# A change to a kernel

A Trainium2 kernel in Tile. Each change is traced through the code before it is run; then its result is given, and at the end why.

## The inputs

From the reference program:

~~~python
D_MODEL = 1024
BATCH = 1
SEQ = 256
DEPTH = 2
CHUNK = 64
Q_BLOCK = 128
N_A_LAYERS = DEPTH // 2
N_B_LAYERS = DEPTH - N_A_LAYERS
SSM_GROUP = 16
SSM_GROUPS = D_MODEL // SSM_GROUP
SSM_STATE = 64
DT_MIN = 0.001
DT_MAX = 0.1
N_HEADS = 16
QK_NOPE_DIM = 64
QK_ROPE_DIM = 32
V_HEAD_DIM = 64
Q_LORA_RANK = 256
KV_LORA_RANK = 256
ROPE_THETA = 10000.0
ATTN_SCALE = 1.0 / math.sqrt(QK_NOPE_DIM + QK_ROPE_DIM)
D_FF = ((8 * D_MODEL + 3 * 256 - 1) // (3 * 256)) * 256
EPS = 1e-6
HEAD_DIM = 64
MEM_LEN = 256
MEM_HEADS = 4
MEM_W = MEM_HEADS * HEAD_DIM
MIX_W = D_MODEL
BR_W = MIX_W - MEM_W
A_HEADS = BR_W // HEAD_DIM
B_HEADS = BR_W // (2 * HEAD_DIM)
LORA_W = 64
LORA_A = 64
N_A = DEPTH // 2
N_B = DEPTH - N_A
A_SHIFT = 3 * BR_W + LORA_W + LORA_A
A_IN = A_SHIFT + BR_W + 2 * MEM_W
B_IN = 2 * BR_W + 2 * MEM_W
NORM_EPS = 1e-6
LNX_EPS = 64e-5
_drawn_inputs = setup_inputs
def setup_inputs(seed=0):
    out = dict(first_inputs(seed))
    for name, value in second_inputs(seed + 1).items():
        if name != "x":
            out[name + "_2"] = value
    return out
def setup_inputs(seed=0):
    import zlib
    import numpy as np
    out = dict(_drawn_inputs(seed))
    spreads = {}
    factors = {'norm1_g': 7.839,
     'norm2_g': 2.709,
     's5_lam_re': 200.0,
     's5_b_glu': 8.0,
     'kv_ada_b': 3.423,
     'kv_norm_g': 8.0,
     'kv_a_norm_g': 8.0,
     'k_nope_norm_g': 8.0,
     'k_rope_norm_g': 8.0,
     'mla_q_norm_g': 8.0,
     'mla_q_nope_norm_g': 8.0,
     'mla_q_rope_norm_g': 8.0,
     'mem_norm_2': 8.0,
     'a_lnx_b_2': 22.008,
     'b_lam_k1_2': 25.53,
     'post_norm_2': 2.799,
     'a_w2_2': 8.0,
     'a_a0_2': 8.0,
     'a_a2_2': 3.308,
     'a_k_k_2': 8.0,
     'a_k_a_2': 8.0,
     'a_r_k_2': 2.908,
     'a_lnx_w_2': 8.0,
     'kv_norm_2': 8.0,
     'b_lam_q2_2': 2.921,
     'b_lam_k2_2': 32.109,
     'b_subln_2': 22.161}
    for name, (base, spread) in spreads.items():
        noise = np.random.default_rng([zlib.crc32(name.encode()), seed]).standard_normal(out[name].shape)
        drawn = base * np.exp(spread * noise) if base else spread * noise
        out[name] = __import__('jax').numpy.asarray(drawn.astype(out[name].dtype))
    for name, factor in factors.items():
        out[name] = (out[name] * factor).astype(out[name].dtype)
    return out
~~~

## The kernel

This version passes the check below. Parts that the changes do not touch are left out, as marked.

~~~python
import itertools
import math
from contextlib import ExitStack
import numpy as np
import concourse.bass as bass
import concourse.tile as tile
from concourse import mybir
F32 = mybir.dt.float32
F32R = mybir.dt.float32r
I32 = mybir.dt.int32
AF = mybir.ActivationFunctionType
ALU = mybir.AluOpType
AX = mybir.AxisListType
D, T, FF = 1024, 256, 2816
# ... lines 15 to 22 left out
def _blocks(w, order=None):
    kb, ob = w.shape[0] // 128, w.shape[1] // 128
    b = w.reshape(kb, 128, ob, 128).transpose(2, 0, 1, 3)
    if order is not None:
# ... lines 27 to 32 left out
def _kblocks(w, order=None):
    b = w.reshape(w.shape[0] // 128, 128, w.shape[1] // 128, 128)
    if order is not None:
# ... lines 36 to 38 left out
def _rowsets(w):
    n = w.shape[1] // WT
# ... lines 41 to 63 left out
def _consts():
    P = np.arange(128)
    f = np.float32
    c = {}
    c["ident"] = np.eye(128, dtype=f)
    c["ones"] = np.ones((128, 128), f)
    c["m4"] = (P[:, None] % 32 == P[None] % 32).astype(f)
    c["bo"] = (P[:, None] // 64 == P[None] // 64).astype(f)
    c["bom"] = c["bo"] / f(64)
    c["shift"] = (P[:, None] + 112 == np.arange(240)[None]).astype(f)
    d16 = np.zeros((128, 16), f)
    d16[P, P % 16] = 1
    c["d16"] = d16
    s, t = P[:, None] % 64, np.arange(64)[None]
    c["tri"] = np.concatenate([(s < t), (s <= t)], 1).astype(f)
# ... lines 79 to 85 stand in the diff
    dist = np.abs(q[..., None] - k).astype(f)
    dist[(k[None, None] // 64) > (q[..., None] // 64)] = 1e30
    c["dist"] = dist.reshape(128, 512)
    kp, qp = np.zeros((128, 2, 2), f), np.zeros((128, 2, 2), f)
    for b in range(2):
        kp[64:, b, b] = -1e30
        qp[:64, b, b] = 1
    c["kpad"] = kp.reshape(128, 4)
    c["qpad"] = qp.reshape(128, 4)
# ... lines 95 to 101 stand in the diff
    x = i["x"][0]
    a["xs"] = x.reshape(32, 8, 4, 16, 16)[:, ::-1].transpose(2, 0, 3, 1, 4).reshape(128, WT)
    a["xT"] = x.T.reshape(8, 128, T).transpose(1, 0, 2).reshape(128, WT)
    a["memT"] = i["mem_2"][0].T.reshape(8, 128, T).transpose(1, 0, 2).reshape(128, WT)
    ada, adb = i["ada_w"], i["ada_b"]
    w = ada[0][:, :2048].reshape(8, 128, 2, 4, 256).transpose(0, 1, 3, 2, 4)
    a["adaH"] = w.reshape(8, 128, WT)
    a["ada0"] = _rowsets(ada[0][:, 2048:])
# ... lines 110 to 122 left out
    a["cols"] = np.concatenate([col(np.ascontiguousarray(cols[n]).reshape(-1)) for n, _ in _col_specs()], 1)
    inv = (1.0 / (np.float32(10000.0) ** (np.arange(0, 32, 2, dtype=np.float32) / np.float32(32)))).astype(np.float32)
# ... lines 125 to 127 left out
    a["rows"] = np.tile(np.concatenate([rows[n] for n, _ in _row_specs()])[None], (128, 1))
    a["pos"] = i["positions"][0].reshape(2, 128).T
    st = lambda v: v.reshape((4, 2, 8) + v.shape[1:])
    lay = lambda v: st(v).transpose(1, 3, 2, 0).reshape(128, 32)
    ldt = np.broadcast_to(i["s5_log_dt"][0][:, None], (64, 64))
    a["s5v"] = np.concatenate([lay(i["s5_lam_re"][0]), lay(i["s5_lam_im"][0]), lay(ldt)], 1)
    lay3 = lambda v: st(v).transpose(1, 3, 2, 0, 4).reshape(128, 512)
# ... lines 135 to 137 left out
    dm = np.zeros((16, 64, 16), np.float32)
    dm[np.arange(16), :, np.arange(16)] = d.T
    a["s5d"] = dm.reshape(16, 1024)
# ... lines 141 to 169 left out
class _W:
    def __init__(self, pool, bufs):
        self.pool, self.bufs = pool, bufs
    def tile(self, shape, dt, **kw):
        return self.pool.tile(shape, dt, bufs=self.bufs, **kw)
class _Flow:
    HOP = .2
    def __init__(self):
        self.t, self.at, self.strands = 0.0, {}, []
        self.busy = {"A": [], "V": [], "G": []}
    def post(self, name, wait=0.0):
        self.at[name] = self.t + wait
    def add(self, rank, steps):
        self.strands.append([rank, self.t, (), steps])
        self.strands.sort(key=lambda s: s[0])
# ... lines 185 to 196 left out
        for engine, length in parts:
            t = self.book(engine, t + self.HOP, length)
        return t + self.HOP
    def run(self):
        inf = float("inf")
        while self.strands:
            due = [max([s[1]] + [self.at.get(n, inf) for n in s[2]]) for s in self.strands]
            i = next((i for i, d in enumerate(due) if d <= self.t), None)
            if i is None:
# ... lines 206 to 209 left out
            try:
                step = next(s[3])
# ... lines 212 to 214 left out
            if isinstance(step, tuple):
                self.t += step[0]
                s[1], s[2] = self.follow(self.t, step[1]), ()
                if len(step) > 2:
                    self.at[step[2]] = s[1]
            else:
                s[1], s[2] = self.t, step
def _go(steps, n=1 << 30):
    for _ in range(n):
        if next(steps, steps) is steps:
            break
class K:
    def __init__(self, tc, a, out):
        self.tc, self.nc, self.a, self.out = tc, tc.nc, a, out
    def act(self, out, in_, func, scale=1.0, bias=0.0, accum=None):
        kw = {}
        if accum is not None:
            kw["accum_out"] = accum
        return self.nc.scalar.activation(out=out, in_=in_, func=func, scale=scale, bias=bias, **kw)
# ... lines 234 to 238 left out
    def mul(self, out, a, b, eng=None):
        return self.tt(out, a, b, ALU.mult, eng)
    def add(self, out, a, b, eng=None):
        return self.tt(out, a, b, ALU.add, eng)
    def sub(self, out, a, b, eng=None):
        return self.tt(out, a, b, ALU.subtract, eng)
    def ts(self, out, a, s1, op0, s2=None, op1=None, eng=None):
        kw = {} if op1 is None else {"op1": op1}
        (eng or self.nc.vector).tensor_scalar(out=out, in0=a, scalar1=s1, scalar2=s2, op0=op0, **kw)
    def stt(self, out, a, s, b, op0, op1, accum=None):
        kw = {} if accum is None else {"accum_out": accum}
        return self.nc.vector.scalar_tensor_tensor(out=out, in0=a, scalar=s, in1=b, op0=op0, op1=op1, **kw)
    def mm(self, out, l, r, start, stop, pos=None):
        kw = {} if pos is None else {"tile_position": pos}
        return self.nc.tensor.matmul(out, l, r, start=start, stop=stop, **kw)
    def T(self, out, in_):
        return self.nc.tensor.transpose(out, in_, self.ident)
    def warm(self, src, n):
        ps = self.ps("aux")
        for i in range(n):
            self.mm(ps[:, 256 * (i % 2):256 * (i % 2) + 256], self.ident, src, True, True)
    def ps(self, tag="mm"):
        return self.banks[tag].tile([128, 512], F32, tag=tag, name="ps_" + tag)
    def psum(self, ctx, **bufs):
        self.banks = {t: ctx.enter_context(self.tc.tile_pool(name="ps" + t, bufs=n, space=bass.MemoryType.PSUM))
                      for t, n in bufs.items()}
# ... lines 265 to 267 left out
    def wtile(self, src, width=WT):
# ... lines 269 to 272 left out
        self.loaded = nc.sync.dma_start(out=raw[:, :width], in_=src)
        self.tc.keep_in_program_order(self.loaded)
        return raw
    def deepen(self, n):
        self.rawq = ExitStack()
        pool = self.rawq.enter_context(self.tc.tile_pool(name="rawq", bufs=n, side="right"))
# ... lines 279 to 298 left out
    def stream(self, src):
        raw, cur = {}, {}
        def get(n, ahead=False):
            t, u = n // 16, n // 4
            if u not in cur:
                if t not in raw:
                    raw.clear()
                    raw[t] = self.wtile(src[t])
# ... lines 307 to 312 left out
            s = slice((n % 4) * 128, (n % 4 + 1) * 128)
# ... lines 314 to 322 left out
    def split(self, hi, lo, src, eng=None):
        self.nc.scalar.copy(out=hi, in_=src)
        self.sub(lo, src, hi.bitcast(F32), eng)
    def proj(self, get, n0, kb, obs, xh, xl, evac, every=0):
        n = n0
        for o in range(0, len(obs), 2):
            ps = self.ps()
            pair = obs[o:o + 2]
            for e, ob in enumerate(pair):
# ... lines 332 to 341 left out
        for _ in self.steps(n, stages):
# ... lines 343 to 349 left out
    def outer(self, src, order, xh, xl, tags=("mm",) * 4, per=4, ahead=0):
        get = self.stream(src)
        ps = [self.ps(t) for t in tags]
# ... lines 353 to 364 left out
    def run(self):
        nc, tc, a = self.nc, self.tc, self.a
        with ExitStack() as ctx:
            P = lambda name, bufs=1, **kw: ctx.enter_context(tc.tile_pool(name=name, bufs=bufs, **kw))
# ... lines 369 to 407 left out
        def load(name, eng, shape=None, dt=F32):
# ... lines 409 to 415 left out
        self.ident = self.c["ident"]
# ... lines 417 to 423 left out
        self.fill, self.after = [], None
# ... lines 425 to 453 left out
        ps = self.ps("gv")
# ... lines 455 to 463 left out
    def gemv(self, src, bias_col, mods, share=None, pool=None):
# ... lines 465 to 498 left out
        row = self.cp.tile([128, 512], F32, tag="gemv", name="gemv")
# ... lines 500 to 507 left out
    def s5(self):
        nc, tc, a, c = self.nc, self.tc, self.a, self.c
        cp = self.cp
        V, G, S_ = nc.vector, nc.gpsimd, nc.scalar
        with ExitStack() as ctx:
# ... lines 513 to 517 left out
            B8 = lambda tag, shape, name, n=1, dt=F32: (old if tag in ("bc", "D", "P") else big).tile(
                shape, dt, tag=tag, name=name, bufs=n)
# ... lines 520 to 531 left out
            dm = dd.rearrange("p a (g e) -> p (a g) e", e=16)
# ... lines 533 to 630 left out
            for e in range(8):
# ... lines 632 to 640 left out
                pv = lambda r, g: Pq[:, r, g].rearrange("p t e -> p (t e)")
# ... lines 642 to 666 left out
            U = B8("U", [128, 16, 128], "U")
# ... lines 668 to 817 left out
    def sumsq(self, tag="aux", pre=6):
        ps = self.ps(tag)
        wait = []
        box = [None]
        def flush(n):
            while len(wait) > n:
                k, sq = wait.pop(0)
# ... lines 825 to 827 left out
        def add(k, x, late=False):
            sq = self.np.tile([128, T], F32, tag="nrm" if k % 7 else "sq", name="sq")
            i = self.act(sq, x, AF.Square)
            if late:
                self.tc.keep_in_program_order(i)
            if k < pre:
                if not k:
                    box[0] = sq
                else:
                    self.add(box[0], box[0], sq, self.nc.gpsimd)
                sq = box[0]
            if k >= pre - 1:
                wait.append((k, sq))
            flush(2)
# ... lines 842 to 848 left out
    def spread(self, r, n, tag="aux"):
        nc = self.nc
        R = self.np.tile([128, T], F32, tag="sprd" + tag, name="sprd", bufs=1 if tag == "st" else 2)
        nc.scalar.copy(out=R.rearrange("p (m d) -> p m d", m=2 * n), in_=r.unsqueeze(2).to_broadcast([128, 2 * n, 128 // n]))
        ps = self.ps(tag)
# ... lines 854 to 978 left out
    def softmax(self, pool, ps, widths, scale, tag, slot=None, norm=True, p=None):
# ... lines 980 to 1002 left out
    def mla_tables(self):
        nc, a, pool = self.nc, self.a, self.memp
        V, G = nc.vector, nc.gpsimd
# ... lines 1006 to 1010 left out
        row = lambda n: rows[:, ROWS[n][0]:ROWS[n][0] + ROWS[n][1]]
# ... lines 1012 to 1030 left out
    def mla(self):
        nc, tc, a, x, m = self.nc, self.tc, self.a, self.x, self.mods[1]
        V, G, S_ = nc.vector, nc.gpsimd, nc.scalar
        with ExitStack() as ctx:
# ... lines 1035 to 1060 left out
            def compress(psl, g, tag):
                cT = [pool.tile([128, 2, T], F32R, tag=f"{tag}cT{p}", name=f"{tag}cT{p}") for p in range(2)]
                for b, ps in enumerate(psl):
                    j = pool.tile([128, 256], F32, tag="junk", name="junk")
                    ss = pool.tile([128, 2], F32, tag="rss", name="rss", bufs=2)
# ... lines 1066 to 1073 left out
                    pv = pt[:, :256].rearrange("p (i t) -> p i t", i=2)
# ... lines 1075 to 1091 left out
            def headnorm(ps, n, w):
                sq = pool.tile([128, 512], F32, tag="hsq", name="hsq", bufs=2)
                ss = pool.tile([128, n], F32, tag=f"hss{n}", name="hss", bufs=2)
# ... lines 1095 to 1097 left out
                V.reciprocal(out=ss, in_=ss)
                return ss
# ... lines 1100 to 1107 left out
            def heads(dst, cT, get, n, i):
                for b, ps in up(cT, get, n):
                    ss = headnorm(ps, 8, 64)
                    self.mul(dst[:, b, 8 * i:8 * i + 8, 0:64], ps.rearrange("p (h d) -> p h d", d=64),
                             ss.unsqueeze(2).to_broadcast([128, 8, 64]))
# ... lines 1113 to 1118 left out
            for b in range(2):
                y = kps[b][:, 256:288]
                j = pool.tile([128, 32], F32, tag="krj", name="krj", bufs=2)
                ss = pool.tile([128, 1], F32, tag="krs", name="krs", bufs=2)
                self.act(j, y, AF.Square, accum=ss)
                self.act(ss, ss, AF.Sqrt, scale=1.0 / 32, bias=self.eps[:, 0:1])
                V.reciprocal(out=ss, in_=ss)
                self.ts(j, y, ss, ALU.mult)
                kr = pool.tile([128, 32], F32, tag="kr", name="kr", bufs=2)
                rope(kr[:, 0:16].unsqueeze(1), kr[:, 16:32].unsqueeze(1), j.unsqueeze(1), b, 1, tk, G)
                G.tensor_copy(out=Kp[:, b, :, 64:96], in_=kr.unsqueeze(1).to_broadcast([128, 16, 32]))
# ... lines 1130 to 1134 left out
            for b, ps in up(cq, qget, 0):
                ss = headnorm(ps, 16, 32)
                y = pool.tile([128, 16, 32], F32, tag="qr", name="qr")
                self.mul(y, ps.rearrange("p (h d) -> p h d", d=32), ss.unsqueeze(2).to_broadcast([128, 16, 32]))
                rope(Qp[:, b, :, 64:80], Qp[:, b, :, 80:96], y, b, 16, tq, (G, V)[b])
# ... lines 1140 to 1149 left out
            def attend(h):
                pt = self.ps("aux")
                for i, t in enumerate((Qp, Kp)):
# ... lines 1153 to 1222 left out
    def mem_keys(self, l, mk=None):
        hi, lo = self.memh
        kc = self.kvp.tile([128, 2, T], F32, name=f"mk{l}")
        self.kv[l] = kc, self.kvp.tile([128, 2, 256], F32, name=f"mv{l}")
        mk, ps = mk or self.stream(self.a[f"wmk{l}"]), self.ps("aux")
        for n in range(16):
            ob, k = n // 8, n % 8
            self.mm3(ps[:, T * ob:T * ob + T], *mk(n), hi[:, k], lo[:, k], k == 0, k == 7)
# ... lines 1231 to 1234 left out
    def mem_values(self, l, get=None, normed=True, tag="aux"):
        hi, lo = self.memh
        get = get or self.stream2(self.a[f"wmv{l}"], 512, 4)
        ps = self.ps(tag)
        for k in range(8):
# ... lines 1240 to 1242 left out
            for b in range(2):
                f = slice(128 * b, 128 * b + 128)
# ... lines 1245 to 1253 left out
    def mem_stages(self, pool, l, q, evac, pst, tags, late=False, tiles=None):
# ... lines 1255 to 1260 left out
        for e in range(2):
            h = slice(64 * e, 64 * e + 64)
# ... lines 1263 to 1278 left out
        def values(hp, b):
            pT, po = hs.pop((hp, b)), self.ps(pst)
            for e in range(2):
                h = slice(64 * e, 64 * e + 64)
# ... lines 1283 to 1285 left out
        return scores, lambda *_: None, turn, values
    def silu2(self, out, ps):
        t = self.np.tile([128, T], F32, tag="si", name="si")
        self.act(t, ps, AF.Tanh, scale=0.5)
        self.stt(out, t, 1.0, ps, ALU.add, ALU.mult)
    def tokrms(self, ss, to=None):
        to = ss if to is None else to
        r = to[:, 2:3]
        self.add(r, ss[:, 0:1], ss[:, 1:2])
# ... lines 1295 to 1297 left out
    def layer_a(self):
        nc, tc, a, x, c = self.nc, self.tc, self.a, self.x, self.c
        V, G, S_ = nc.vector, nc.gpsimd, nc.scalar
        E2 = math.exp(-0.5) / 2
        with ExitStack() as ctx:
            self.psum(ctx, mm=2, sv=2, st=2, el=2)
            hh, hl = self.h
            self.memc.close()
            self.lo = [G]
            dram = ctx.enter_context(tc.tile_pool(name="xd", bufs=1, space=bass.MemoryType.DRAM))
            pool = ctx.enter_context(tc.tile_pool(name="la", bufs=1))
            tl = lambda shape, name, bufs=1, dt=F32: pool.tile(shape, dt, name=name, tag=name, bufs=bufs)
            self.consts("cstR", pool, G)
            self.consts("cstE", self.ring[0][0], G, tag="raw")
            half = tl([128, 18], "half")
            self.ts(half[:, 0:12], self.col("w0", 0, 12), 0.5, ALU.mult)
            self.ts(half[:, 12:18], self.col("ka", 0, 6), 0.5, ALU.mult)
            omu = tl([128, 19], "omu")
            self.ts(omu, self.col("mu", 0, 19), -1.0, ALU.mult, 1.0, ALU.add)
            ones = tl([128, 64], "ones64")
            G.memset(ones, 1.0)
            win = self.win
            xd = dram.tile([128, 2048], F32, name="xd")
            xt = pool.tile([128, 2048], F32, tag="NB", name="xt")
            for j in range(4):
                ps = self.ps("sv")
                for i in range(4):
                    self.T(ps[:, 128 * i:128 * i + 128], x[:, 4 * (j % 2) + i, 128 * (j // 2):128 * (j // 2) + 128])
                (S_.copy if j % 2 else V.tensor_copy)(out=xt[:, 512 * j:512 * j + 512], in_=ps)
# ... lines 1327 to 1333 stand in the diff
            gm = tl([128, 2, T], "gm")
            tw = tl([128, T], "tw")
            z, st = {}, {}
            def zmix(ob, ps, out):
                self.act(out, ps, AF.Identity, scale=omu[:, ob:ob + 1])
                self.stt(out[:, 1:], ps[:, 0:T - 1], self.col("mu", ob), out[:, 1:], ALU.mult, ALU.add)
            def evac(i, ps):
                ob = A_ORDER[i]
                if ob == 18:
# ... lines 1343 to 1346 left out
                elif ob < 18:
                    kind, hp = ob // 6, ob % 6
                    if kind == 2:
                        t = pool.tile([128, 64 + T], F32, tag="zv", name="zv", bufs=2)
                        G.memset(t[:, 0:64], 0.0)
# ... lines 1352 to 1357 left out
                    if kind == 2:
                        elem(hp)
                elif ob < 25:
                    self.silu2(gs[:, ob - 19], ps)
                elif ob < 27:
# ... lines 1363 to 1365 left out
            def headsum(sq, tag="aux"):
                ps = self.ps(tag)
                for b in range(2):
                    self.mm(ps[:, 2 * b:2 * b + 2], sq[:, 128 * b:128 * b + 128], c["bo"][:, 0:128:64], True, True)
                return ps[:, 0:4]
            EL, SV, STL, GN, ME, AHEAD = (1.0, 2.6, 4.2), (3.0, 0.1, 9.5, 0.9), (0.55, 0.65, 1.2, 0.7), (1.3, 2.2, 1.6), (2.6, 0.8), 3
            def elem(hp):
                r, k, v = z[0, hp], z[1, hp], z[2, hp]
                yield [f"elem{hp - 2}"] * (hp > 1) + [f"gn{hp // HB - 2}"] * (hp >= NBD)
                if hp % HB == 0:
                    st["SAV", hp // HB] = pool.tile([128, HB, 4, 128], F32, tag="SAV", name="SAV", bufs=2)
                    G.memset(st["SAV", hp // HB][0:64], 0.0)
                t = lambda n, w=T, b=2: pool.tile([128, w], F32, tag="e_" + n, name="e_" + n, bufs=b)
                c4 = lambda q: q.rearrange("p (c t) -> p c t", c=4)
                sq = t("sq")
                self.act(sq, k, AF.Square, scale=self.col("kk", hp))
                w2a2 = t("w2a2", 256, 1)
                G.dma_start(out=w2a2, in_=a["w2a2"][hp])
# ... lines 1384 to 1391 left out
                self.ts(rs, headsum(sq, "el"), 1e-12, ALU.max)
                self.tt(rs, rs, self.eps[:, 3:4].to_broadcast([128, 4]), ALU.pow, G)
                cs = t("cs")
                for q in range(4):
                    s_ = slice(64 * q, 64 * q + 64)
# ... lines 1397 to 1399 left out
                G.memset(Pp[:, :, 0:1], 1.0)
                self.act(Pp[:, :, 1:65], c4(cs), AF.Exp, scale=-E2)
                self.act(Pi, cs, AF.Exp, scale=E2)
                G.tensor_copy(out=PL[:, hp], in_=Pp[:, :, 64])
# ... lines 1404 to 1406 left out
                sav = st["SAV", hp // HB]
# ... lines 1408 to 1416 left out
                if hp < NBD:
                    G.memset(bd, 0.0)
# ... lines 1419 to 1422 left out
                for h in range(2):
                    q = slice(64 * h, 64 * h + 64)
                    self.stt(bd[q, :, h, 0], c4(kk)[q], -1.0, Pp[q, :, 0:64], ALU.mult, ALU.mult)
                    self.mul(bd[q, :, h, 1], c4(r)[q], Pp[q, :, 1:65], G)
                rk = t("sq")
                self.stt(rk, r, self.col("rk", hp), kn, ALU.mult, ALU.mult)
                yield .22, EL[2]
                AM = pool.tile([128, 4, 2, 2, 64], F32, tag="AM", name="AM", bufs=4)
                for cp in range(2):
# ... lines 1432 to 1436 left out
                    self.mul(AM[:, 2 * cp:2 * cp + 2].rearrange("p c h z t -> p (c h) (z t)"),
                             pa.rearrange("p (n w) -> p n w", n=4), c["tri"].unsqueeze(1).to_broadcast([128, 4, 128]))
# ... lines 1439 to 1446 left out
                self.mm(pb[:, :T], c["bo"], rk, True, True)
                bon = pool.tile([128, T], F32, tag="bon", name="bon", bufs=4)
                self.mul(bon, pb[:, :T], v[:, 64:])
                self.act(bon, bon, AF.Identity, bias=self.col("lnb", hp))
                st[hp] = AM, BKt, bon, bd
                flow.post(f"elem{hp}", 1.0)
                yield .86, 0
            def solve(b):
# ... lines 1455 to 1463 stand in the diff
                    dm = pool.tile([64, 4, 2, 4, 16], F32, tag="dm", name="dm")
                    self.mul(dm.rearrange("p c h b i -> p (c h) (b i)"), AM[0:64, :, :, 0].rearrange("p c h t -> p (c h) t"),
                             c["bm16"][0:64].unsqueeze(1).to_broadcast([64, 8, 64]))
                    for h in range(2):
# ... lines 1468 to 1473 stand in the diff
                    pn = self.ps("sv")
                    for e in range(2):
                        m = 2 * m2 + e
                        self.mm(pn[:, NC_ * e:NC_ * e + NC_], c["sel"][:, 128 * m:128 * m + 128],
                                D_.rearrange("p u i -> p (u i)"), True, True)
                    S_.copy(out=NB[:, 2 * m2:2 * m2 + 2].rearrange("p m u i -> p (m u i)"), in_=pn[:, :2 * NC_])
                    yield .43, SV[1]
                U = pool.tile([128, 4 * HB, 16], F32, tag="U", name="Us")
                V.tensor_copy(out=U, in_=c["d16"].unsqueeze(1).to_broadcast([128, 4 * HB, 16]))
                pr = pool.tile([128, 4 * HB, 16], F32, tag="Upr", name="Upr")
                for i in range(1, 16):
# ... lines 1485 to 1517 stand in the diff
                        self.add(t, pv, addto)
                def right(i):
                    pR = self.ps("sv")
                    for q in range(4):
                        for h in range(2):
# ... lines 1523 to 1534 stand in the diff
                flow.add(0, states(b, U64, Rb))
                if b < 2:
                    flow.add(1, solve(b + 1))
            def states(b, U64, Rb):
                S, h0 = None, b * HB
                SAV = st["SAV", b]
                for q in range(4):
                    if q == 0:
                        R = Rb[:, :, 0]
                    else:
                        pR = self.ps("st")
                        for i in range(HB):
                            for h in range(2):
                                self.mm(pR[64 * h:64 * h + 64, 64 * i:64 * i + 64], st[h0 + i][3][:, q, h, 0], S[:, i], True, True,
                                        (0, 64 * h))
                        R = pool.tile([128, HB, 64], F32, tag="R", name="R")
                        self.add(R, pR[:, :64 * HB].rearrange("p (i v) -> p i v", i=HB), Rb[:, :, q])
                        yield .33, STL[0]
# ... lines 1553 to 1560 stand in the diff
                    if q < 3:
                        pN = self.ps("st")
                        for i in range(HB):
                            for h in range(2):
                                self.mm(pN[64 * h:64 * h + 64, 64 * i:64 * i + 64], st[h0 + i][1][:, q, 64 * h:64 * h + 64],
                                        SAV[:, i, q, 64 * h:64 * h + 64], True, True, (0, 64 * h))
                        S2 = pool.tile([128, HB, 64], F32, tag="S", name="S", bufs=2)
                        pv = pN[:, :64 * HB].rearrange("p (i v) -> p i v", i=HB)
                        pl = PL[:, h0:h0 + HB, q:q + 1].to_broadcast([128, HB, 64])
                        if q:
                            self.add(S2, pv, S)
                            self.mul(S2, S2, pl)
                        else:
                            self.mul(S2, pv, pl)
                        d += .33
                    pY = self.ps("st")
                    for i in range(HB):
                        AM, _, _, bd = st[h0 + i]
                        for h in range(2):
                            o = pY[64 * h:64 * h + 64, 64 * i:64 * i + 64]
                            self.mm(o, SAV[:, i, q, 64 * h:64 * h + 64], AM[:, q, h, 1], True, q == 0, (0, 64 * h))
                            if q:
                                self.mm(o, S[:, i], bd[:, q, h, 1], False, True, (0, 64 * h))
                    S_.copy(out=yb[:, h0:h0 + HB, q], in_=pY[:, :64 * HB].rearrange("p (i t) -> p i t", i=HB))
                    d += .33 if q == 0 else .65
                    if q < 3:
                        S = S2
                    yield d, STL[2] if q < 3 else STL[3]
                hps = range(h0, h0 + HB)
                ys = [yb[:, hp].rearrange("p c t -> p (c t)") for hp in hps]
                pm = self.ps("st")
                for i, y in enumerate(ys):
# ... lines 1593 to 1595 left out
                for y in ys:
                    sqs.append(self.np.tile([128, T], F32, tag="sq", name="gsq"))
                    self.act(sqs[-1], y, AF.Square)
                yield .86, GN[0]
                pv = self.ps("st")
                for i, sq in enumerate(sqs):
                    for e in range(2):
                        self.mm(pv[:, 4 * i + 2 * e:4 * i + 2 * e + 2], sq[:, 128 * e:128 * e + 128], c["bo"][:, 0:128:64], True, True)
                rs = pool.tile([128, 4 * HB], F32, tag="grs", name="grs", bufs=2)
                self.ts(rs, pv[:, 0:4 * HB], 1.0 / 64, ALU.mult, LNX_EPS, ALU.add)
                self.tt(rs, rs, self.eps[:, 3:4].to_broadcast([128, 4 * HB]), ALU.pow, G)
                yield .86, GN[1]
                for i, (hp, y) in enumerate(zip(hps, ys)):
                    self.stt(y, y, self.col("lnw", hp), self.spread(rs[:, 4 * i:4 * i + 4], 2, "st"), ALU.mult, ALU.mult)
                    self.add(y, y, st[hp][2], G)
# ... lines 1611 to 1613 left out
            def products():
                n, obs = 0, list(range(29))
                while obs:
# ... lines 1617 to 1627 left out
                    for e, i in enumerate(pair if n > 16 or len(obs) < 27 else ()):
                        for k in range(8):
# ... lines 1630 to 1632 left out
                            self.lo = [V, G] if n >= 32 else [V]
# ... lines 1634 to 1637 left out
                    for i in pair:
                        ob = A_ORDER[i]
                        if ob < 18 and ob % 6 > 1:
                            yield [f"elem{ob % 6 - 2}"]
                    for e, i in enumerate(pair):
                        evac(i, ps[:, e * T:(e + 1) * T])
                        ob = A_ORDER[i]
                        if 12 <= ob < 18:
                            flow.add(2, elem(ob - 12))
# ... lines 1647 to 1649 left out
                yield [f"elem{hp}" for hp in range(6)]
                flow.post("free")
                ch = st["ch"] = self.hp.tile([128, 8, T], F32R, tag="hh", name="ch")
                cl = st["cl"] = self.hp.tile([128, 8, T], F32R, tag="hl", name="cl")
                wout = self.stream2(a["wout0"], 512, 4)
                psl = st["psl"] = [[self.ps(t) for _ in range(2)] for t in ("mm", "el")]
# ... lines 1656 to 1661 left out
                for m, hp in enumerate(O_ORDER):
                    if m == 6:
                        st["x0"] = pool.tile([128, 2048], F32, tag="NB", name="x0")
                        nc.scalar.dma_start(out=st["x0"], in_=xd)
                        st["row"] = pool.tile([128, 1024], F32, tag="AM", name="post", bufs=4)
                        nc.scalar.dma_start(out=st["row"], in_=a["rows"][:, ROWS["post0"][0]:])
# ... lines 1668 to 1681 left out
            def mevac(hp, b, ps):
                f = slice(128 * b, 128 * b + 128)
                t = pool.tile([128, 128], F32, tag="S", name="catm", bufs=2)
                self.stt(t, gm[:, hp, f], 0.5, ps, ALU.mult, ALU.mult)
                self.split(st["ch"][:, 6 + hp, f], st["cl"][:, 6 + hp, f], t)
            def memory():
                yield ["free", "gn1"]
                P_ = [pool.tile([128, 512], F32, tag="BKt", name="mp", bufs=4) for _ in range(2)]
                Pt = [pool.tile([128, 2, 2, 128], F32, tag="e_BK", name="mpT", bufs=2) for _ in range(2)]
# ... lines 1691 to 1699 left out
                for hp in range(2):
                    two = [one(2 * hp), one(2 * hp + 1)]
                    for k in range(3):
                        for i, g in enumerate(two):
                            d, lat = next(g)
                            yield d, lat - .86 if i else 0
                    flow.post(f"mem{hp}", 1.2)
            flow = _Flow()
            flow.add(3, products())
            flow.add(4, memory())
            flow.add(1, solve(0))
            self.lo = [V]
            with tc.manual_schedule(engines={mybir.EngineType.PE}):
                flow.run()
            xo = x.rearrange("p k t -> p (k t)")
            ss = [pool.tile([128, 3], F32, name=f"yss{b}") for b in range(2)]
            yo = [pool.tile([128, 2, 512], F32, tag="AM", name="yo", bufs=4) for _ in range(2)]
            sq = lambda b, e, src: self.act(pool.tile([128, 512], F32, tag=("X", "T16", "U32", "dm")[2 * b + e], name="ysq"), src,
                                            AF.Square, accum=ss[b][:, e:e + 1])
            f = lambda b, e: slice(1024 * b + 512 * e, 1024 * b + 512 * e + 512)
            with tc.manual_schedule(engines={mybir.EngineType.Activation, mybir.EngineType.DVE, mybir.EngineType.Pool}):
                r = []
                for b in range(2):
                    for e in range(2):
                        ps = st["psl"][b][e]
                        sq(b, e, ps)
                        self.mul(yo[b][:, e], ps, st["row"][:, 512 * e:512 * e + 512])
                    r.append(self.tokrms(ss[b]))
                for b in range(2):
                    for e in range(2):
                        self.stt(xo[:, f(b, e)], yo[b][:, e], r[b], st["x0"][:, f(b, e)], ALU.mult, ALU.add)
    def layer_b(self):
        nc, tc, a, x, c = self.nc, self.tc, self.a, self.x, self.c
        V, G, S_ = nc.vector, nc.gpsimd, nc.scalar
        with ExitStack() as ctx:
            self.parts(ctx, 3)
            pool = ctx.enter_context(tc.tile_pool(name="lb", bufs=1))
            tl = lambda shape, name, bufs=1, dt=F32: pool.tile(shape, dt, name=name, tag=name, bufs=bufs)
            self.lo = [V]
            kB = tl([128, 6, 2, T], "kB")
            vt = tl([128, 2, BR], "vB")
            qB = tl([128, 6, T], "qB")
            gs, qm, gm = tl([128, 6, T], "gsB"), tl([128, 2, T], "qmB"), tl([128, 2, T], "gmB")
            get = self.stream2(a["wkvv"], 384, 4)
            xt = x.rearrange("p k t -> p (k t)")
            yo = tl([128, 2048], "yo")
# ... lines 1746 to 1755 left out
            with tc.manual_schedule(engines={mybir.EngineType.Activation, mybir.EngineType.DVE, mybir.EngineType.PE}):
                for n in range(2):
                    get(n, True)
                turned += [self.ps("aux") for _ in range(4)]
# ... lines 1760 to 1764 left out
                s2 = tl([128, 2, 3], "s2")
                for b in range(2):
                    for e in range(2):
                        f = slice(1024 * b + 512 * e, 1024 * b + 512 * e + 512)
                        self.act(yo[:, f], xt[:, f], AF.Square, accum=s2[:, b, e:e + 1])
                r2 = [self.tokrms(s2[:, b]) for b in range(2)]
            self.lo = [V, V, G]
            rows = tl([128, ROWS["post0"][0] - ROWS_M], "rowsB")
            with tc.issue_after(self.loaded.ins):
                self.consts("cstB", pool, nc.sync)
                nc.sync.dma_start(out=rows, in_=a["rows"][:, ROWS_M:ROWS["post0"][0]])
            row = lambda n: rows[:, ROWS[n][0] - ROWS_M:ROWS[n][0] - ROWS_M + ROWS[n][1]]
            def kevac(ob, ps):
                for e in range(2):
                    h = slice(64 * e, 64 * e + 64)
                    self.mul(kB[h, ob, e], ps[h], R2[h])
            psl = [[self.ps() for _ in range(2)] for _ in range(2)]
# ... lines 1782 to 1794 left out
            with tc.issue_after(self.parted[0].ins), tc.issue_after(self.parted[1].ins):
                lam = tl([128, 3], "lam")
                lj = tl([128, 64], "lamj")
                for i in range(2):
                    self.stt(lj, row(f"lq{i + 1}"), 1.0, row(f"lk{i + 1}"), ALU.mult, ALU.mult, accum=lam[:, i:i + 1])
# ... lines 1800 to 1802 left out
                sub = tl([128, 1], "sub")
                self.ts(sub, self.col("subln"), (1.0 - LAM_INIT) * 0.5, ALU.mult)
            with tc.issue_after(self.plo.ins):
                for e in range(2):
                    G.memset(kB[64 - 64 * e:128 - 64 * e, :, e], 0.0)
            R2 = tl([128, T], "R2")
# ... lines 1809 to 1814 left out
            def evac(ob, ps):
                if ob < 6:
                    self.stt(qB[:, ob], ps, 0.125, R2, ALU.mult, ALU.mult)
                elif 12 <= ob < 14:
# ... lines 1819 to 1828 left out
            def scores(h, b):
# ... lines 1830 to 1833 left out
                self.stt(s[:, :2 * n].rearrange("p (c k) -> p c k", c=2),
                         c["dist"][:, 256 * b:256 * b + n].unsqueeze(1).to_broadcast([128, 2, n]), -SLOPES[h],
# ... lines 1836 to 1850 left out
            def values(h, b):
# ... lines 1852 to 1855 left out
                ss = pool.tile([128, 1], F32, tag="oss", name="oss", bufs=4)
                self.act(j, po[:, :128], AF.Square, accum=ss)
                self.stt(ss, ss, 1.0 / 128, q[:, 1:2], ALU.mult, ALU.add)
                self.tt(ss, ss, self.eps[:, 3:4], ALU.pow, G)
                oc = pool.tile([128, 128], F32, tag="on", name="on", bufs=3)
                self.ts(oc, po[:, :128], ss, ALU.mult)
                hs[h, b] = oc
            def done(h, b):
# ... lines 1864 to 1866 left out
                f = slice(128 * b, 128 * b + 128)
                self.stt(t, pt[:, 0:128], sub, gs[:, h, f], ALU.mult, ALU.mult)
                self.split(ch[:, h, f], cl[:, h, f], t)
            def mevac(hp, b, ps):
                t = pool.tile([128, 128], F32, tag="catb", name="catm2", bufs=2)
                f = slice(128 * b, 128 * b + 128)
                self.stt(t, gm[:, hp, f], 0.5, ps, ALU.mult, ALU.mult)
                self.split(ch[:, 6 + hp, f], cl[:, 6 + hp, f], t)
            skip = lambda *_: None
            st = (scores, skip, turn, values, skip, done)
            mst = self.mem_stages(pool, 1, qm, mevac, "aux", (("mkB", 1), ("cp", 3), ("mpT", 2)), True) + (skip, skip)
            items = [(st, (h, b)) for h in range(6) for b in range(2)] + [(mst, (hp, b)) for hp in range(2) for b in range(2)]
# ... lines 1879 to 1883 left out
            def outs():
                psl.extend([self.ps() for _ in range(2)] for _ in range(2))
# ... lines 1886 to 1894 left out
            for _ in steps:
                next(acc)
                next(acc)
            for _ in acc:
                pass
            ss = [tl([128, 3], f"yss{b}") for b in range(2)]
            f = lambda b, e: slice(1024 * b + 512 * e, 1024 * b + 512 * e + 512)
            r = {}
            def mul(b, e):
                self.mul(yo[:, f(b, e)], psl[b][e], row("post1")[:, 512 * e:512 * e + 512])
# ... lines 1905 to 1908 left out
            with tc.manual_schedule(engines={mybir.EngineType.Activation, mybir.EngineType.DVE}):
                for b in range(2):
                    for e in range(2):
                        self.act(pool.tile([128, 512], F32, tag="sc", name="ysq", bufs=2), psl[b][e], AF.Square, accum=ss[b][:, e:e + 1])
                mul(0, 0)
                mul(0, 1)
                r[0] = self.tokrms(ss[0])
# ... lines 1916 to 1918 left out
                r[1] = self.tokrms(ss[1])
# ... lines 1920 to 1922 left out
def kernel(**inputs):
# ... lines 1924 to 1927 left out
    a = {k: nc.dram_tensor("in_" + k, v.shape, mybir.dt.from_np(v.dtype), kind="ExternalInput").ap() for k, v in arrays.items()}
# ... lines 1929 to 1933 left out
~~~

## The check

Each version is built for the chip and then run in the instruction-level simulator with its race detector on. The run must end, and the outputs must be finite and agree with the reference within bounds. A version can fail by a data race, a semaphore race, a deadlock, NaN or inf, wrong values, a read of memory that it has not written, or a refusal by the build. The simulator fills memory that was never written with NaN and refuses most reads of bytes that still belong to an earlier tile. Tile gives a tile its slot at its first write; tiles of one tag take their slots in the order in which the code first writes them, while other ready work may be reordered; a deadlock over slots is found when the kernel is built. The race detector takes semaphore waits and drains, with what follows from them, as order. Queue order serves between TensorE's matmuls and transposes, except in the row-tile case below; on another engine it does not order a compute instruction's write after an earlier compute instruction's read, whatever the distance. It also counts as data races, when nothing orders them, two engines on one PSUM bank and 32-partition quadrant, reads included; two matmuls from different row tiles of one tiling mode into one bank and quadrant; and two Pool instructions in which different Q7 cores both read or both write the same 16 partitions, the cores being counted from each operand's start partition. A wait on an engine's compute instruction covers its earlier compute instructions. Most reads of SBUF or PSUM bytes last written under another tensor's name are refused, padding included.

## Change 1, to the kernel above

~~~diff
--- before.py
+++ after.py
@@ -79,7 +79,7 @@
     c["bm16"] = (s // 16 == t // 16).astype(f)
     c["bm32"] = ((s // 32 == t // 32) & (s // 16 != t // 16)).astype(f)
     c["bm64"] = (s // 32 != t // 32).astype(f)
-    c["bd8"] = (P[:, None] // 16 == np.arange(8)[None]).astype(f)
+    c["bd4"] = (P[:, None] % 64 // 16 == np.arange(4)[None]).astype(f)
     c["sel"] = np.concatenate([((P[:, None] // 16 == P[None] // 16) & (P[:, None] % 16 == m)).astype(f) for m in range(16)], 1)
     q = P[:, None] + 128 * np.arange(2)[None]
     k = np.arange(256)
@@ -95,7 +95,7 @@
     return c
 _C = _consts()
 CG = {"cst1": ["ident", "d16", "ones", "bo", "bom"], "cstS": ["m4", "shift"], "cstM": ["kpad", "qpad"],
-      "cstR": ["tri", "bm16", "bm32", "bm64", "bd8"], "cstE": ["sel"], "cstB": ["dist"]}
+      "cstR": ["tri", "bm16", "bm32", "bm64", "bd4"], "cstE": ["sel"], "cstB": ["dist"]}
 def pack(inp):
     i = {k: np.asarray(v) for k, v in inp.items()}
     a = {}
@@ -1327,7 +1327,7 @@
             nc.scalar.dma_start(out=xd, in_=xt)
             HB, NBD = 2, 4
             BD = [tl([128, 4, 2, 2, 64], f"BD{i}") for i in range(NBD)]
-            A32, A64 = (tl([128, 4, 2, 64], n) for n in ("A32", "A64"))
+            A32, A64 = ([tl([128, 4, 64], f"{n}{i}") for i in range(HB)] for n in ("A32", "A64"))
             PL = tl([128, 6, 4], "PL")
             yb = tl([128, 6, 4, 64], "yb")
             gs, qm = x[:, 0:6], x[:, 6:8]
@@ -1455,9 +1455,6 @@
                 h0, NC_ = b * HB, 64 * HB
                 yield [f"am{h0 + i}" for i in range(HB)]
                 D_ = pool.tile([128, 4 * HB, 16], F32, tag="D", name="D")
-                if not h0:
-                    for t in (A32, A64):
-                        G.memset(t, 0.0)
                 yield [f"elem{h0 + i}" for i in range(HB)]
                 for i in range(HB):
                     AM = st[h0 + i][0]
@@ -1468,6 +1465,11 @@
                         V.tensor_reduce(out=D_[64 * h:64 * h + 64, 4 * i:4 * i + 4], in_=dm[:, :, h].rearrange("p c b i -> p c i b"),
                                         axis=AX.X, op=ALU.add)
                 self.add(D_, D_, c["d16"].unsqueeze(1).to_broadcast([128, 4 * HB, 16]))
+                for t, mk in ((A32, "bm32"), (A64, "bm64")):
+                    for i in range(HB):
+                        for h in range(2):
+                            self.mul(t[i][64 * h:64 * h + 64], st[h0 + i][0][0:64, :, h, 0],
+                                     c[mk][0:64].unsqueeze(1).to_broadcast([64, 4, 64]))
                 yield 0, SV[0]
                 NB = pool.tile([128, 16, 4 * HB, 16], F32, tag="NB", name="NB")
                 for m2 in range(8):
@@ -1485,33 +1487,31 @@
                     o = pr[:, :, 0:i + 1]
                     self.mul(o, NB[:, 0:i + 1, :, i].rearrange("p m u -> p u m"), U[:, :, 0:i + 1])
                     V.tensor_reduce(out=U[:, :, i], in_=o, axis=AX.X, op=ALU.add)
-                NB = pool.tile([128, 4, 4, 128], F32, tag="NB", name="UB")
-                UB = NB[:, 0:HB].rearrange("p i u (b w) -> p (i u) b w", b=8)
-                self.mul(UB, U.unsqueeze(2).to_broadcast([128, 4 * HB, 8, 16]),
-                         c["bd8"].unsqueeze(1).unsqueeze(3).to_broadcast([128, 4 * HB, 8, 16]))
+                NB = pool.tile([128, 4, 4, 64], F32, tag="NB", name="UB")
+                UB = NB[:, 0:HB].rearrange("p i u (b w) -> p (i u) b w", b=4)
+                self.mul(UB, U.unsqueeze(2).to_broadcast([128, 4 * HB, 4, 16]),
+                         c["bd4"].unsqueeze(1).unsqueeze(3).to_broadcast([128, 4 * HB, 4, 16]))
                 yield 0, SV[2]
                 yield [f"gn{b - 1}"] if b else []
                 Rb = pool.tile([128, HB, 4, 64], F32, tag="Rb", name="Rb", bufs=2)
-                own = lambda tag: pool.tile([128, 4, 128], F32, tag=tag, name=tag)
+                own = lambda tag: pool.tile([128, 4, 64], F32, tag=tag, name=tag)
                 AMs = [st[h0 + i][0] for i in range(HB)]
                 ub = [NB[:, i] for i in range(HB)]
                 T16 = [own("T16"), NB[:, 2]]
                 X = [own("X"), NB[:, 3]]
                 U32 = [own("U32"), own("dm")]
-                U64 = [pool.tile([128, 4, 128], F32, tag="U64", name="U64", bufs=HB + 1) for _ in range(HB)]
-                def below(t, mk, i):
-                    for h in range(2):
-                        self.mul(t[64 * h:64 * h + 64, :, h], AMs[i][0:64, :, h, 0], c[mk][0:64].unsqueeze(1).to_broadcast([64, 4, 64]))
-                    return t.rearrange("p c h t -> p c (h t)")
+                U64 = [pool.tile([128, 4, 64], F32, tag="U64", name="U64", bufs=HB + 1) for _ in range(HB)]
                 def step(t, l, r=None, addto=None):
                     ps = self.ps("sv")
                     for q in range(4):
-                        o = ps[:, 128 * q:128 * q + 128]
-                        if r is None:
-                            self.T(o, l[:, q])
-                        else:
-                            self.mm(o, l[:, q], r[:, q], True, True)
-                    pv = ps.rearrange("p (c n) -> p c n", c=4)
+                        for h in range(2):
+                            f = slice(64 * h, 64 * h + 64)
+                            o = ps[f, 64 * q:64 * q + 64]
+                            if r is None:
+                                self.mm(o, l[f, q], self.ident[f, f], True, True, (64 * h, 64 * h))
+                            else:
+                                self.mm(o, l[f, q], r[f, q], True, True, (64 * h, 64 * h))
+                    pv = ps[:, :256].rearrange("p (c n) -> p c n", c=4)
                     if addto is None:
                         S_.copy(out=t, in_=pv)
                     else:
@@ -1523,12 +1523,12 @@
                             self.mm(pR[64 * h:64 * h + 64, 64 * q:64 * q + 64], AMs[i][:, q, h, 0],
                                     st["SAV", b][:, i, q, 64 * h:64 * h + 64], True, True, (0, 64 * h))
                     V.tensor_copy(out=Rb[:, i].rearrange("p c v -> p (c v)"), in_=pR[:, :256])
-                for n, (f, d) in enumerate(((right, .45), (lambda i: step(T16[i], ub[i]), .43),
-                                            (lambda i: step(X[i], below(A32, "bm32", i), T16[i]), .86),
-                                            (lambda i: step(U32[i], X[i], ub[i], ub[i]), .86),
-                                            (lambda i: step(T16[i], U32[i]), .43),
-                                            (lambda i: step(X[i], below(A64, "bm64", i), T16[i]), .86),
-                                            (lambda i: step(U64[i], X[i], U32[i], U32[i]), .86))):
+                for n, (f, d) in enumerate(((right, .45), (lambda i: step(T16[i], ub[i]), .25),
+                                            (lambda i: step(X[i], A32[i], T16[i]), .47),
+                                            (lambda i: step(U32[i], X[i], ub[i], ub[i]), .47),
+                                            (lambda i: step(T16[i], U32[i]), .25),
+                                            (lambda i: step(X[i], A64[i], T16[i]), .47),
+                                            (lambda i: step(U64[i], X[i], U32[i], U32[i]), .47))):
                     for i in range(HB):
                         f(i)
                         yield d, SV[3] if i == HB - 1 and n else 0
@@ -1553,8 +1553,8 @@
                     pS = self.ps("st")
                     for i in range(HB):
                         for h in range(2):
-                            self.mm(pS[0:64, 128 * i + 64 * h:128 * i + 64 * h + 64], U64[i][:, q, 64 * h:64 * h + 64], R[:, i],
-                                    True, True, (0, 0))
+                            self.mm(pS[0:64, 128 * i + 64 * h:128 * i + 64 * h + 64], U64[i][64 * h:64 * h + 64, q],
+                                    R[64 * h:64 * h + 64, i], True, True, (64 * h, 0))
                     V.tensor_copy(out=SAV[0:64, :, q], in_=pS[0:64, :128 * HB].rearrange("p (i v) -> p i v", i=HB))
                     yield .45, STL[1]
                     d = 0
~~~

### Trace

1. The diff, hunk by hunk.
- `_consts`: `bd8` [128,8] becomes `bd4` [128,4], keyed on `P % 64 // 16`.
- `CG`: `cstR` lists `bd4` in place of `bd8`.
- `A32`, `A64`: each becomes a list of HB=2 tiles [128,4,64], tags A320, A321, A640, A641.
- `solve`: the Pool memsets of `A32` and `A64` go.
- `solve`: eight VectorE multiplies fill `A32[i]` and `A64[i]` after the add into `D_`.
- `UB`, `own` and `U64` shrink from 128 to 64 columns; `below` goes; `step` issues eight 64x64 matmuls into one "sv" bank at positions (0,0) and (64,64).
- The stage list uses `A32[i]` and `A64[i]` directly, with new delays.
- `states`: the `pS` matmuls take 64-partition operands at position `(64 * h, 0)`, all into `pS[0:64]` of one "st" bank.

2. Constants. `bd4[p, b]` is 1 where `p % 64 // 16 == b`: p=0 gives b=0, p=37 gives b=2, p=64 gives b=0, p=127 gives b=3. The broadcast `[128, 4 * HB, 4, 16]` is [128,8,4,16]. `UB` is `NB[:, 0:2]` of [128,4,4,64] split with b=4, also [128,8,4,16]. The old row p held U at block `p // 16` of 8, that is at columns 64h + 16(p%64//16). The new row holds the same block without the 64h offset. The loader `consts` is left out; both the dictionary and `CG` carry the new name.

3. Are `A32` and `A64` read unwritten without the memsets? The old tiles had an h axis, and `below` wrote only `t[64h:64h+64, :, h]`, so the off-diagonal halves needed zeros. The new line writes `t[i][64 * h:64 * h + 64]` for h=0 and h=1, all of [4,64], so partitions 0-63 and 64-127 are covered for each of the four tiles. This comes before the first `step` that reads them. The memsets carried only the order memset before `below`, and no reader depends on it now.

4. Are the new multiplies legal? Both inputs, `st[h0 + i][0][0:64, :, h, 0]` and `c[mk][0:64]`, are in SBUF and start at partition 0, so the VectorE hang condition of two SBUF inputs in different quadrants is not met. The shapes are [64,4,64] on all three operands. `AM` is in `st` because `yield [f"elem{h0 + i}" ...]` precedes the read.

5. Does `solve(b + 1)` overwrite `A32` early? It is added only after the stage loop of `solve(b)` ends (`flow.add(1, solve(b + 1))`), so every TensorE read of batch b is traced before the VectorE write of batch b+1. These are single tiles, and Tile derives the write-after-read wait from that history.

6. Slots and space. `T16`, `X`, `U32` and the second "dm" tile drop to 1024 bytes a partition. Their tags stay sized by the [128,512] `ysq` tiles and by `dm`. `A32` and `A64` took 2 x 2048 bytes and now take 4 x 1024, the same 4096. `U64` halves from 3 x 2048 to 3 x 1024. The order of first writes in tags "NB", "dm" and "U64" is unchanged, so no new slot cycle appears.

7. Values in `step`. With `r is None` the matmul computes `l[f, q].T @ ident[f, f]`, the transpose of the 64x64 block; `ident[64:128, 64:128]` is a 64x64 identity starting at partition 64. With `r` given it computes `l[f,q].T @ r[f,q]`, the diagonal block of the old product. The eight outputs cover partitions 0-127 and columns 0-255, and `pv = ps[:, :256]` reads exactly that. Every matmul has start=True and none accumulates, so clearing the written-bits of the bank harms nothing. The position matches the operands: row 64h from `l[f]`, column 64h from `ps[f]`.

8. Do the `step` matmuls collide in PSUM? They alternate between row tiles inside one bank:
- q=0, h=0: rows 0-63, output partitions 0-63 (quadrants 0, 1), columns 0-63.
- q=0, h=1: rows 64-127, output partitions 64-127 (quadrants 2, 3), columns 0-63.
- q=3, h=1: rows 64-127, quadrants 2, 3, columns 192-255.
Row tile 0 always lands in quadrants 0-1 and row tile 64 in quadrants 2-3. The check counts one bank and quadrant, so within a tile the pair is apart. When the slot is reused, the earlier tile has been released after its evacuation, which followed its matmuls through a semaphore. The Trainium skill, "PSUM — Partial Sum Buffer", quotes AWS as forbidding different row tiles in the same bank at the same time, with no mention of quadrants, so some doubt stays here; its measured error is stated per bank and quadrant.

9. The `pS` matmuls in `states`, first trip b=0, q=0. The tile is one bank, `self.ps("st")`, [128,512] fp32.
- i=0, h=0: `U64[0][0:64, 0]`, `R[0:64, 0]`, position (0,0), output `pS[0:64, 0:64]`.
- i=0, h=1: `U64[0][64:128, 0]`, `R[64:128, 0]`, position (64,0), output `pS[0:64, 64:128]`.
- i=1, h=0: position (0,0), output `pS[0:64, 128:192]`.
- i=1, h=1: position (64,0), output `pS[0:64, 192:256]`.
All four are 64x64 matmuls of one tiling mode, and all write quadrants 0 and 1 of the same bank. The row tile alternates 0, 64, 0, 64. Before the change all four had 128 rows at (0,0), a single row tile.

10. Does anything order i=0, h=0 against i=0, h=1? They are consecutive TensorE instructions, with no drain, no other engine's instruction and no dependency through another engine between them. Both wait on the same producers: `U64[0]` from the add in `step`, and `R` from the `V.tensor_copy` into `Rb`. Neither wait follows from the first matmul's completion. Tile gives two TensorE instructions queue order only, and `manual_schedule` on PE fixes issue order, which the check does not accept across row tiles. Disjoint columns do not help: the Trainium skill, "PSUM — Partial Sum Buffer", states that a different address in the same bank and quadrant still collides, and that two writes from different row tiles of one tiling mode into one bank and quadrant raise the error. The pair is a bank conflict, and it recurs for each q from 0 to 3 and each b from 0 to 2.

11. Values of `pS`, briefly. The old form contracted `U64[i][:, q, 64h:64h+64]`, zero outside rows 64h to 64h+63, with all of `R[:, i]`. The new form contracts the nonzero rows only, which gives the same sum. The copy `pS[0:64, :128 * HB]` reads columns 0-255, all written.

12. The build. Positions (64,64) and (64,0) agree with the start partitions of operands and outputs, and each output lies within one bank. The printed lines give no ground for a refusal.

13. Weighing. Steps 2 to 7 and 11 close on constants, coverage, slots and values. Step 8 is at most a possible conflict of the same class. Step 10 is certain on every schedule, since no semaphore separates the row tiles, and it is met at `states(0)`, q=0, at the latest. The forecast is a data race, a PSUM bank conflict between row tiles 0 and 64 on `pS[0:64]`.

Verdict before the run: it fails with a data race (chance of passing: 5 in 100).

### Result

The version failed with a data race.

~~~text
PsumBankConflict: PSUM bank conflict (core 0): PE WRITE(ps_st_9802) and the earlier PE WRITE(ps_st_9802) both use PSUM bank 4, partitions 0-31, and nothing orders them: the earlier instruction is PE instruction #5442 and engine PE is only synchronized with PE instructions through #5424. PSUM collision: two Tensor Engine matmuls from different row tiles (stationary operands at SBUF partitions 0 and 64, tiling mode 64x64) write the same PSUM bank quadrant (partitions 0-63 and 0-63) without ordering. The PE array runs different row tiles of one tiling mode concurrently; on trn2 this is NRT error 1004 (PSUM_COLLISION) at 4 or more fp32 columns per matmul and silently wrong sums at 1-2 columns.
Prior Instruction I-9803 :  PE Matmult wait:S[DVE_49]>=1206 out=[dt.float32@ps_st_9802_set:[[512, 64], [1, 64]]] in=[dt.float32@Rb_9549_set:[[512, 64], [1, 64]], dt.float32@U64_9554_set:[[256, 64], [1, 64]]] start_tensor_calc=True stop_tensor_calc=True tile_size=(64, 64) tile_position=(0, 0) 
Current Instruction I-9804 :  PE Matmult out=[dt.float32@ps_st_9802_set+64:[[512, 64], [1, 64]]] in=[dt.float32@Rb_9549_set+32768:[[512, 64], [1, 64]], dt.float32@U64_9554_set+16384:[[256, 64], [1, 64]]] start_tensor_calc=True stop_tensor_calc=True tile_size=(64, 64) tile_position=(64, 0) 
~~~

## Trying a fix

Steps 9 and 10 found it: I-9803 at (0, 0) and I-9804 at (64, 0) both write partitions 0-63 of ps_st_9802, PSUM bank 4. The repair can separate their quadrants: output at column tile 64 * h, then two copies, needs no further bank.

~~~diff
--- before.py
+++ after.py
@@ -1554,7 +1554,9 @@
                     for i in range(HB):
                         for h in range(2):
-                            self.mm(pS[0:64, 128 * i + 64 * h:128 * i + 64 * h + 64], U64[i][64 * h:64 * h + 64, q],
-                                    R[64 * h:64 * h + 64, i], True, True, (64 * h, 0))
-                    V.tensor_copy(out=SAV[0:64, :, q], in_=pS[0:64, :128 * HB].rearrange("p (i v) -> p i v", i=HB))
+                            self.mm(pS[64 * h:64 * h + 64, 64 * i:64 * i + 64], U64[i][64 * h:64 * h + 64, q],
+                                    R[64 * h:64 * h + 64, i], True, True, (64 * h, 64 * h))
+                    for h in range(2):
+                        V.tensor_copy(out=SAV[0:64, :, q, 64 * h:64 * h + 64],
+                                      in_=pS[64 * h:64 * h + 64, :64 * HB].rearrange("p (i v) -> p i v", i=HB))
                     yield .45, STL[1]
                     d = 0
~~~

Row tile 0 now writes only quadrants 0 and 1, row tile 64 only 2 and 3, the arrangement that `step` already uses. Both copies read exactly the 128 written columns and fill all of `SAV[0:64, :, q]`. The "st" tile count stays the same. The new risks are the copy from PSUM partitions 64-127 to SBUF partitions 0-63, and a value or race fault that the first stop hid; both look small. Chance of passing: 88 in 100.

The patched version passed the check.

The run confirms the cure: row tiles 0 and 64 now write different quadrants of `pS`, and the check passed; it was not run on a chip. No order is added between the two matmuls. The patch keeps the 64-row operands and gives up the single copy into `SAV`: each trip now makes two. The copy from PSUM partitions 64-127 to SBUF partitions 0-63 gave values within bounds. The same patch left `step` as it was.

## Why change 1 failed

The rule that decides the case stands in the message and in the Trainium skill, "PSUM — Partial Sum Buffer": two matmuls from different row tiles of one tiling mode must not write one bank and quadrant unordered, disjoint columns included. Before the change a single row tile made queue order enough.

A chip would be harmed by the failing version too (not run): that page gives error 1004 from 4 fp32 columns per matmul, and these write 64.

In the patched version both `step` and `pS` have different row tiles in one bank, in different quadrants. The message speaks of bank and quadrant; the AWS sentence quoted on that page speaks of the whole bank, so their safety on a chip stays open.

The trace in hindsight. Steps 9 and 10 decided it and hold: they name the pair i=0, h=0 and i=0, h=1 on `pS[0:64]`.

Step 8's doubt is settled for the checker only: the patched version keeps the `step` matmuls at (0,0) and (64,64) in one bank and passes. The build accepted positions (64,64) and (64,0), as step 12 expected; the patched version uses only the first for the changed matmuls of row tile 64.

Step 2 rested on the left-out `consts`; the pass bears it out. Step 10 named the producers of both operands from printed lines; the message shows a DVE wait on the first matmul, without naming its producer.

To carry over. When a change gives matmuls different row positions, for example by cutting a 128-row matmul into 64-row ones, list the bank and output partitions of each. Those from different row tiles of one tiling mode that write one bank and quadrant with no order between them collide, even at disjoint columns; queue order is not enough.
